# A change to a kernel

A Trainium2 kernel in Tile. Each change is traced through the code before it is run; then its result is given, and at the end why.

## The inputs

From the reference program:

~~~python
D_MODEL = 1024
BATCH = 1
SEQ = 128
DEPTH = 1
DEC_BATCH = 1
DEC_SEQ = 512
PAST_LEN = 128
GRID_W = 64
NA_HEADS = 8
HEAD_DIM = 64
NA_WIDTH = NA_HEADS * HEAD_DIM
WIN_R = 8
WIN_C = 16
ROPE_BASE = 10000.0
DN_HEADS = 8
DN_DK = 64
DN_DV = 64
DN_QK_WIDTH = DN_HEADS * DN_DK
DN_V_WIDTH = DN_HEADS * DN_DV
DN_CONV_CH = 2 * DN_QK_WIDTH + DN_V_WIDTH
CONV_W = 5
CHUNK = 64
D_FF = 4 * D_MODEL
N_MOD = 6
EPS = 1e-6
NEG_INF = -1e30
IN_SIZES = (NA_WIDTH, NA_WIDTH, NA_WIDTH, DN_CONV_CH, 2 * DN_HEADS, 2 * DN_HEADS, DN_V_WIDTH, D_MODEL, D_MODEL)
IN_COLS = 3 * NA_WIDTH + DN_CONV_CH + 4 * DN_HEADS + DN_V_WIDTH + 2 * D_MODEL
kernel_name = 'neighbourhood_deltanet_flow_step'
_drawn_inputs = setup_inputs
def setup_inputs(seed: int = 0) -> dict:
    key = jax.random.key(seed)
    ks = jax.random.split(key, 24)
    f32 = jnp.float32
    def nrm(k, shape, s):
        return jax.random.normal(k, shape, f32) * s
    dt = jnp.exp(jax.random.uniform(ks[16], (DEPTH, 2, DN_HEADS), f32, math.log(1e-3), math.log(1e-1)))
    return {
        'x_prompt': nrm(ks[0], (BATCH, SEQ, D_MODEL), 1.0),
        'x_sample': nrm(ks[1], (DEC_BATCH, DEC_SEQ, D_MODEL), 1.0),
        'c': nrm(ks[2], (DEC_BATCH, D_MODEL), 1.0),
        'cache_na_k': nrm(ks[3], (DEC_BATCH, DEPTH, NA_HEADS, PAST_LEN, HEAD_DIM), 1.0),
        'cache_na_v': nrm(ks[4], (DEC_BATCH, DEPTH, NA_HEADS, PAST_LEN, HEAD_DIM), 1.0),
        'state_delta': nrm(ks[5], (DEC_BATCH, DEPTH, 2, DN_HEADS, DN_DK, DN_DV), DN_DK ** -0.5),
        'c_ctx': nrm(ks[6], (D_MODEL,), 1.0),
        'w_ada': nrm(ks[7], (DEPTH, D_MODEL, N_MOD * D_MODEL), 0.5 * D_MODEL ** -0.5),
        'b_ada': nrm(ks[8], (DEPTH, N_MOD * D_MODEL), 0.02),
        'norm_pre1': 1.0 + nrm(ks[9], (DEPTH, D_MODEL), 0.05),
        'norm_post1': 1.0 + nrm(ks[10], (DEPTH, D_MODEL), 0.05),
        'norm_pre2': 1.0 + nrm(ks[11], (DEPTH, D_MODEL), 0.05),
        'norm_post2': 1.0 + nrm(ks[12], (DEPTH, D_MODEL), 0.05),
        'w_in': nrm(ks[13], (DEPTH, D_MODEL, IN_COLS), D_MODEL ** -0.5),
        'conv_w': nrm(ks[14], (DEPTH, CONV_W, DN_CONV_CH), CONV_W ** -0.5),
        'a_log': jnp.log(jax.random.uniform(ks[15], (DEPTH, 2, DN_HEADS), f32, 1.0, 16.0)),
        'dt_bias': dt + jnp.log(-jnp.expm1(-dt)),
        'dn_norm': 1.0 + nrm(ks[17], (DEPTH, DN_DV), 0.05),
        'na_rpb': nrm(ks[18], (DEPTH, NA_HEADS, 2 * WIN_R - 1, 2 * WIN_C - 1), 0.02),
        'w_ao': nrm(ks[19], (DEPTH, NA_WIDTH, D_MODEL), NA_WIDTH ** -0.5),
        'w_do': nrm(ks[20], (DEPTH, DN_V_WIDTH, D_MODEL), DN_V_WIDTH ** -0.5),
        'w_out': nrm(ks[21], (DEPTH, D_MODEL, D_MODEL), D_MODEL ** -0.5),
        'w_ff1': nrm(ks[22], (DEPTH, D_MODEL, D_FF), D_MODEL ** -0.5),
        'w_ff2': nrm(ks[23], (DEPTH, D_FF, D_MODEL), D_FF ** -0.5),
    }
def setup_inputs(seed=0):
    import zlib
    import numpy as np
    out = dict(_drawn_inputs(seed))
    spreads = {}
    factors = {'norm_post1': 3.523,
     'norm_pre2': 3.638,
     'norm_post2': 4.072,
     'dn_norm': 3.936,
     'na_rpb': 200.0,
     'cache_na_k': 2.699}
    for name, (base, spread) in spreads.items():
        noise = np.random.default_rng([zlib.crc32(name.encode()), seed]).standard_normal(out[name].shape)
        drawn = base * np.exp(spread * noise) if base else spread * noise
        out[name] = __import__('jax').numpy.asarray(drawn.astype(out[name].dtype))
    for name, factor in factors.items():
        out[name] = (out[name] * factor).astype(out[name].dtype)
    return out
~~~

## The kernel

This version passes the check below. Parts that the changes do not touch are left out, as marked.

~~~python
from contextlib import ExitStack
import numpy as np
import concourse.bass as bass
import concourse.tile as tile
from concourse import mybir
from concourse._compat import with_exitstack
F32 = mybir.dt.float32
F32R = mybir.dt.float32r
BF16 = mybir.dt.bfloat16
I32 = mybir.dt.int32
AF = mybir.ActivationFunctionType
ALU = mybir.AluOpType
AX = mybir.AxisListType
PSUM = bass.MemoryType.PSUM
P = 128
D = 1024
KT = 8
T = 640
HP = 4
EPS = 1e-6
NEG = -1e30
TILES = [(0, 128), (128, 128), (256, 128), (384, 128), (512, 128)]
HALVES = [(0, 320), (320, 320)]
FILL = ("qv", "vqmqmqmqmqmqmqmgmgagagagagagagaggagggggg")
PAIRS = [(0, 0), (1, 4), (2, 3), (3, 2), (4, 1)]
_CW = {}
# ... lines 27 to 29 left out
    same = (p[:, None] // 64) == (p[None, :] // 64)
# ... lines 31 to 54 left out
    res = []
    for i, parts in enumerate(packs):
# ... lines 57 to 72 left out
    for half, pp in ((0, pos // 64), (1, pos % 64)):
# ... lines 74 to 81 left out
def body(ctx: ExitStack, tc: tile.TileContext, I, O, dbg=None):
    nc = tc.nc
    dbg = dbg or {}
    V, S, G, PE = nc.vector, nc.scalar, nc.gpsimd, nc.tensor
# ... lines 86 to 88 left out
    cpool = ctx.enter_context(tc.tile_pool(name="cpool", bufs=1))
    wpool = ctx.enter_context(tc.tile_pool(name="wpool", bufs=4))
    pp = ctx.enter_context(tc.tile_pool(name="pp", bufs=2, space=PSUM))
    def ps_mm():
        return pp.tile([P, 512], F32, tag="mm", name="ps_mm", bufs=2)
    def ps_tp():
        return pp.tile([P, 512], F32, tag="tp", name="ps_tp", bufs=2)
    def ps_tb():
        return pp.tile([P, 512], F32, tag="tb", name="ps_tb", bufs=1)
# ... lines 98 to 105 left out
    def C(n):
        i, o, w = _CW[n]
        return cst[i][:, o : o + w]
# ... lines 109 to 115 left out
    def newton_rsqrt(pool, x, n, tag, post=1.0):
        y = pool.tile([P, n], F32, tag=tag + "y", name=tag + "y")
        t = pool.tile([P, n], F32, tag=tag + "t", name=tag + "t")
        i = pool.tile([P, n], I32, tag=tag + "i", name=tag + "i")
        V.tensor_scalar(i, x.bitcast(I32), 1, None, op0=ALU.logical_shift_right)
        V.tensor_scalar(y.bitcast(I32), i, -1.0, float(0x5F3759DF), op0=ALU.mult, op1=ALU.add)
        for it in range(3):
            V.scalar_tensor_tensor(t, y, -0.5, y, op0=ALU.mult, op1=ALU.mult)
            V.tensor_tensor(t, t, x, op=ALU.mult)
            V.scalar_tensor_tensor(y, t, 1.5, y, op0=ALU.add, op1=ALU.mult)
        if post != 1.0:
            V.tensor_scalar(y, y, post, None, op0=ALU.mult)
        return y
# ... lines 129 to 131 left out
    raw3 = [None, 0]
    def load_raw(src, pool=None, tag="raw"):
        if raw3[0] and tag == "raw":
            raw3[1] += 1
            if raw3[1] % 3 == 0:
                pool, tag = (raw3[0], 1), "raw3"
        pool = pool or (rawp if tag == "raw" else (wpool, 4))
        raw = pool[0].tile([P, 1024], F32, tag=tag, name="raw", bufs=pool[1])
        with tc.issue_after(behind[0]) if behind else ExitStack():
            lastd[0] = nc.sync.dma_start(raw, src).ins
        return raw
    def split(raw, kt, n, pool=None, eng=V):
        pool = pool or wpool
        hi = pool.tile([P, 1024], F32R, tag="whi", name="whi")
        lo = pool.tile([P, 1024], F32R, tag="wlo", name="wlo")
        S.copy(hi, raw)
        eng.tensor_tensor(lo, raw, hi.bitcast(F32), op=ALU.subtract)
        return [x.rearrange("p (k n) -> p k n", k=kt) for x in (hi, lo)]
    def load_w(src, kt, n, pool=None, eng=V):
        return split(load_raw(src), kt, n, pool, eng)
    def load_tok(src, n, pool=None):
        kt = 1024 // n
        res = []
        for i in range(src.shape[-1] // 1024):
            hi, lo = load_w(src[:, i * 1024 : i * 1024 + 1024], kt, n, pool)
            res += [(hi[:, j], lo[:, j]) for j in range(kt)]
        return res
    def mm3(out, pairs):
        n = len(pairs)
        for i, (ah, al, bh, bl) in enumerate(pairs):
            PE.matmul(out, ah, bh, start=(i == 0), stop=False)
            PE.matmul(out, ah, bl, start=False, stop=False)
            PE.matmul(out, al, bh, start=False, stop=(i == n - 1))
    csl = cpool.tile([P, KT, 32], F32, tag="csl", name="csl")
    b_ada = cpool.tile([P, 48], F32, tag="b_ada", name="b_ada")
    npre = cpool.tile([P, 16], F32, tag="npre", name="npre")
    mod1 = cpool.tile([P, 2, 8, 2], F32, tag="mod1", name="mod1")
    mod2 = cpool.tile([P, 2, 8, 2], F32, tag="mod2", name="mod2")
    g_d = tc.dram_tile([2, 2, D], F32, name="g_d")
    with tc.tile_pool(name="small0", bufs=1) as sp0:
        c2 = sp0.tile([P, 16], F32, tag="c2", name="c2")
        nc.scalar.dma_start(c2, I["c2"])
        nc.scalar.dma_start(b_ada, I["b_ada_c"])
        nc.scalar.dma_start(npre, I["norm_pre_c"])
        th0 = sp0.tile([P, 16], F32, tag="th0", name="th0")
        S.activation(th0, c2, AF.Tanh, scale=0.5)
        V.memset(csl, 0.0)
# ... lines 179 to 186 stand in the diff
            PE.matmul(ps[32 * g : 32 * g + 32, :256], csl[:, k, :], raws[k // 4][:, g, :],
                      start=(k < 4), stop=(k >= 4), tile_position=(0, 32 * g))
        rows = pool.tile([P, 256], F32, tag="gth", name="adarow", bufs=3)
        S.copy(rows, ps[:, :256])
        return rows
    def ada_cols(rows, kk, dst, bcol, nsel, pool):
        pc = ps_mm()
        for i in range(2):
            PE.matmul(pc[:, 2 * i : 2 * i + 2], rows[:, i * 128 : i * 128 + 128], C("sel"), start=True, stop=True)
        V.tensor_scalar(dst[:, 0, kk], pc[:, 0:2], b_ada[:, bcol + kk : bcol + kk + 1], None, op0=ALU.add)
# ... lines 197 to 208 stand in the diff
    def gate_bcast(which, pool):
        gB = pool.tile([P, 2, D], F32, tag="gB", name="gB", bufs=1)
        for r in range(2):
            nc.scalar.dma_start(gB[:, r], g_d[which, r : r + 1, :].to_broadcast([P, D]))
        return gB
    hctx = ExitStack()
    hpool = hctx.enter_context(tc.tile_pool(name="hpool", bufs=1))
    hhi = hpool.tile([P, KT, T], F32R, tag="hhi", name="hhi")
    hlo = hpool.tile([P, KT, T], F32R, tag="hlo", name="hlo")
    gctx = ExitStack()
    gp = gctx.enter_context(tc.tile_pool(name="gp", bufs=3, side="right", reuse_waits="tile"))
    rctx = ExitStack()
    tk = rctx.enter_context(tc.tile_pool(name="tk", bufs=1))
    ba = tk.tile([P, 5, 32], F32, tag="ba", name="ba")
    kqS = tk.tile([P, 2, HP, 644], F32, tag="kqS", name="kqS")
    kt = tk.tile([P, 5, 512], F32, tag="kt", name="kt")
# ... lines 225 to 229 left out
    SX = tk.tile([P, 10, 5, 8], F32, tag="SX", name="SX")
    rq2 = tk.tile([P, 10, 8], F32, tag="rq2", name="rq2")
    z_d = tc.dram_tile([P, 5, 512], F32, name="z_d")
    qk_d = tc.dram_tile([HP, 2, P, T], F32, name="qk_d")
    v_d = tc.dram_tile([5, P, 512], F32, name="v_d")
    vs_d = tc.dram_tile([2, 5, P, 512], F32, name="vs_d")
# ... lines 236 to 238 left out
    cv = cvx.enter_context(tc.tile_pool(name="cv", bufs=1, side="right", reuse_waits="tile"))
# ... lines 240 to 245 left out
    with tc.tile_pool(name="xp", bufs=1, side="right") as xp:
# ... lines 247 to 251 left out
        with tc.manual_schedule(engines={mybir.EngineType.SP}):
# ... lines 253 to 280 left out
            for kk in range(KT + AHEAD):
# ... lines 282 to 292 left out
                for r, sl in ((0, slice(0, 128)), (1, slice(128, 640))):
                    S.activation(hhi[:, k, sl], xT[k][:, sl], AF.Identity,
                                 scale=mod1[:, 1, k, r : r + 1], bias=mod1[:, 0, k, r : r + 1])
# ... lines 296 to 298 left out
                for t in range(5):
                    a, w = TILES[t]
                    ah, al, bh, bl = hhi[:, k, a : a + w], hlo[:, k, a : a + w], zh[:, k % 2], zl[:, k % 2]
# ... lines 302 to 310 left out
    def tok_pairs(t, w):
        a, n = TILES[t]
        return [(hhi[:, k, a : a + n], hlo[:, k, a : a + n], *w[k]) for k in range(KT)]
    def feat_pairs(whi, wlo, half):
        a, w = HALVES[half]
        return [(whi[:, k], wlo[:, k], hhi[:, k, a : a + w], hlo[:, k, a : a + w]) for k in range(KT)]
# ... lines 317 to 320 left out
        ps = zps[t]
        zz = cv.tile([P, 512], F32, tag="zz", name="zz", bufs=2)
        zt = cv.tile([P, 512], F32, tag="zt", name="zt", bufs=2)
        S.activation(zt, ps, AF.Tanh, scale=0.5)
        V.scalar_tensor_tensor(zz, zt, 1.0, ps, op0=ALU.add, op1=ALU.mult)
        G.tensor_tensor(zz, zz, dnw, op=ALU.mult)
# ... lines 327 to 331 left out
    for half in range(2):
        a, w = HALVES[half]
        ps = ps_mm()
# ... lines 335 to 341 left out
    ps = ps_mm()
# ... lines 343 to 352 left out
    V.tensor_scalar(t1, t1, 1.0, None, op0=ALU.add)
# ... lines 354 to 356 left out
    S.activation(t2, t2, AF.Exp, scale=-1.0)
    V.tensor_scalar(t3, t2, 2.0, None, op0=ALU.add)
    V.reciprocal(t3, t3)
    V.tensor_tensor(t2, t2, t3, op=ALU.mult)
    V.tensor_tensor(t3, t2, t2, op=ALU.mult)
# ... lines 362 to 364 left out
        V.tensor_tensor(po, po, t3, op=ALU.mult)
        V.tensor_scalar(po, po, 2.0 / n, None, op0=ALU.add)
    V.tensor_tensor(po, po, t2, op=ALU.mult)
    V.scalar_tensor_tensor(po, t1, 0.0, po, op0=ALU.max, op1=ALU.add)
# ... lines 369 to 381 left out
    for hq in range(2):
        hs = slice(64 * hq, 64 * hq + 64)
# ... lines 384 to 412 left out
    cb = cbx.enter_context(tc.tile_pool(name="cb", bufs=1, side="right", reuse_waits="tile"))
# ... lines 414 to 425 left out
    o, _ = _CW["h0"][1:]
    halves2 = cst[1][:, o + 127 : o + 129]
    for x in range(3):
        sT = (kqS[:, 1], kqS[:, 0], vT)[x]
        pss = ps_tb() if x == 0 else None
        for hp in range(HP):
# ... lines 432 to 468 left out
        if x < 2:
            s4 = cb.tile([P, 40], F32, tag="s4", name="s4")
            V.tensor_scalar(s4, ss.rearrange("p t h -> p (t h)") if x else pss[:, :40], 4 * EPS, None, op0=ALU.add)
            rs = newton_rsqrt(cb, s4, 40, "l2", post=(0.0625 if x == 0 else 1.0)).rearrange("p (t h) -> p t h", t=5)
# ... lines 473 to 486 left out
            for par in range(2):
                sl = slice(64 * par, 64 * par + 64)
# ... lines 489 to 494 left out
    od_d = tc.dram_tile([HP, P, T], F32, name="od_d")
    o_d = tc.dram_tile([5, P, 512], F32, name="o_d")
    gt_d = tc.dram_tile([16, P, T], F32, name="gt_d")
    dctx = ExitStack()
    dpx = ExitStack()
    dp = dpx.enter_context(tc.tile_pool(name="dp", bufs=1, side="right", reuse_waits="tile"))
    dn = dctx.enter_context(tc.tile_pool(name="dn", bufs=1, reuse_waits="tile"))
    rawp[:] = [gp, 2]
    kx = tk.tile([P, 2, 640], F32, tag="xa1", name="kx")
    KQb = [[dn.tile([P, 512], F32, tag=f"KQ{d}{i}", name=f"KQ{d}{i}") for d in range(2)] for i in range(2)]
    KQb.append([kx.rearrange("p a c -> p (a c)")[:, 512 * d : 512 * d + 512] for d in range(2)])
    YZb = [[dn.tile([P, 512], F32, tag=f"YZ{d}{i}", name=f"YZ{d}{i}") for i in range(2)] for d in range(2)]
# ... lines 507 to 509 left out
    def bch(ap):
        return ap.unsqueeze(2).to_broadcast([P, 8, 64])
    def h8(ap):
        return ap.rearrange("p (h d) -> p h d", h=8)
    def tmp(name):
        return dp.tile([P, 512], F32, tag="tmp", name=name, bufs=2)
    def transpose4(src, out, ps=None):
        ps = ps_tp() if ps is None else ps
        for hp in range(HP):
            PE.transpose(ps[:, hp * 128 : hp * 128 + 128], src[:, hp * 128 : hp * 128 + 128], ident)
        S.copy(out.rearrange("p a b -> p (a b)"), ps)
    def decay(rl, neg, ps, scale=1.0):
        PE.matmul(ps, rl[0:30, 0:128], rl[0:30, 128:640], start=True, stop=False)
        PE.matmul(h8(ps), idb, negb[:, neg].unsqueeze(1).to_broadcast([P, 8, 64]), start=False, stop=True)
        Dm = tmp("Dm")
        S.activation(Dm, ps, AF.Exp, scale=scale)
        return Dm
    def hq_view(ap):
        return ap.rearrange("p (a q d) -> p q a d", a=4, q=2)
    HS = [slice(0, 64), slice(64, 128)]
    def grams(m):
        res = [ps_tp().rearrange("p (i a d) -> p i a d", i=2, a=4) for hq in range(2)]
        for hp in range(HP):
            for par in range(2):
                a = TS[m] + 64 * par
                for hq, hs in enumerate(HS):
                    PE.matmul(res[hq][HS[par], :, hp], kqS[hs, 0, hp, a : a + 64], kqS[hs, :, hp, a : a + 64], start=True, stop=True)
        return res
    QD = [slice(32 * i, 32 * i + 32) for i in range(4)]
    seen = set()
# ... lines 540 to 546 stand in the diff
            nc.gpsimd.dma_start(rls[d][6:30, 0:128], aj_d[5 * d + m].rearrange("a h t -> (a h) t"))
# ... lines 548 to 559 stand in the diff
                hc = slice(64 * h, 64 * h + 64)
                S.activation(DB[:, hc], Dm[:, hc], AF.Copy, scale=bp[:, m, 8 * d + h : 8 * d + h + 1])
            if d == 1:
                yield
                Dm = decay(rls[1], 1, ps_tb())
            if gr is None or mf != mb:
                if known:
                    gr = [gst[d][:, hq] for hq in range(2)]
                else:
                    gr = grams(m)
# ... lines 570 to 608 stand in the diff
            for qd in range(4):
                c0 = h * 64 + 32 * (qd % 2)
                PE.matmul(pg_[QD[qd], u * 32 : u * 32 + 32], U[32 * qd : 32 * qd + 16, d, c0 : c0 + 32],
                          Zp[32 * qd : 32 * qd + 16, u], start=True, stop=True, tile_position=(32 * qd, 32 * qd))
        Gm = dp.tile([P, 16, 32], F32, tag="Gm", name="Gm")
        S.copy(flat(Gm), pg_)
        yield
        pc_ = ps_tp()
        for u in range(16):
            for qd in range(4):
                PE.matmul(pc_[QD[qd], u * 32 : u * 32 + 32], Gm[QD[qd], u], Yp[QD[qd], u], start=True, stop=True,
                          tile_position=(32 * qd, 32 * qd))
        V.tensor_tensor(Yp[:, :, 16:32], Yp[:, :, 16:32], pc_.rearrange("p (u c) -> p u c", u=16)[:, :, 16:32], op=ALU.subtract)
        Zp = dp.tile([P, 16, 32], F32, tag="Zq", name="Zq")
        V.transpose(flat(Zp), flat(Yp))
        yield
        pg2 = ps_tb()
        for u in range(16):
            d, h = u // 8, u % 8
            for par in range(2):
                r1, r2 = QD[2 * par], QD[2 * par + 1]
                PE.matmul(pg2[r2, u * 32 : u * 32 + 32], U[r1, d, h * 64 + 32 : h * 64 + 64], Zp[r1, u], start=True, stop=True,
                          tile_position=(64 * par, 64 * par + 32))
        Gm = dp.tile([P, 16, 32], F32, tag="Gm", name="Gm")
        for par in range(2):
            r2 = QD[2 * par + 1]
            S.copy(flat(Gm)[r2], pg2[r2])
        yield
        pc2 = ps_tp()
        for h in range(8):
            for par in range(2):
                r1, r2 = QD[2 * par], QD[2 * par + 1]
                PE.matmul(pc2[r1, h * 32 : h * 32 + 32], Gm[r2, h], Yp[r2, h], start=True, stop=True,
# ... lines 642 to 648 stand in the diff
            S.copy(h8(YZ[1])[QD[qd], :, c0 : c0 + 32], Zp[QD[qd], 8:16])
        for par in range(2):
# ... lines 651 to 664 stand in the diff
        St = st[0]
        hv = halves(si, m)
        ts = [h[0] for h in hv]
        fx = [SX[:, si, i] for i in range(5)]
        def bhq(f, hq):
            return f[:, hq::2].unsqueeze(2).to_broadcast([P, 4, 64])
        if St is not None:
            ps = [ps_st(2 * hq).rearrange("p (i a d) -> p i a d", i=2, a=4) for hq in range(2)]
            for i in range(2):
                for hp in range(HP):
                    for d in range(2):
# ... lines 676 to 685 stand in the diff
        for h in range(8):
            hc = slice(h * 64, h * 64 + 64)
            for d in range(2):
                PE.matmul(pv[ts[d], hc], pr["YZ"][d][ts[d], hc], r[ts[d], hc], start=True, stop=True)
        if not last:
            vd = dn.tile([P, 512], F32, tag="vd", name="vd", bufs=1)
# ... lines 692 to 713 stand in the diff
            for hp in range(HP):
                for hq, hs in enumerate(HS):
                    hc = slice(128 * hp + 64 * hq, 128 * hp + 64 * hq + 64)
                    for d in range(2):
                        PE.matmul(pS[d][hs, hp], kt[ts[d], m[d], hc], vd[ts[d], hc], start=True, stop=True)
            for d in range(2):
                if St is not None:
                    V.tensor_tensor(Sn[:, d], Sn[:, d], pS[d], op=ALU.add)
                else:
                    S.copy(Sn[:, d], pS[d])
            st[0] = Sn
        o1 = ps_st(1)
        for h in range(8):
            hc = slice(h * 64, h * 64 + 64)
            for d in range(2):
                PE.matmul(o1[ts[d], hc], pr["KQD"][d][ts[d], hc], vn[ts[d], hc], start=True, stop=True)
        if not first:
            V.tensor_tensor(ot, ot, o1, op=ALU.add)
        elif St is not None:
            V.tensor_tensor(ot, qS, o1, op=ALU.add)
        else:
# ... lines 735 to 899 stand in the diff
    rctx.close()
    lctx = ExitStack()
    mctx = ExitStack()
    mb = mctx.enter_context(tc.tile_pool(name="mb", bufs=1, reuse_waits="tile"))
    brh = [None, mb.tile([P, HP, T], F32R, tag="aoh", name="aoh")][::-1]
    brl = [None, mb.tile([P, HP, T], F32R, tag="aol", name="aol")][::-1]
    dop = mb.tile([P, KT, T], F32, tag="dop", name="dop")
    mg = mctx.enter_context(tc.tile_pool(name="mg", bufs=1, reuse_waits="tile"))
    mcx = ExitStack()
    mc = mcx.enter_context(tc.tile_pool(name="mc", bufs=1, reuse_waits="tile"))
    with (
        tc.tile_pool(name="at0", bufs=2, side="right", reuse_waits="tile") as at0,
        tc.tile_pool(name="at", bufs=2, side="right", reuse_waits="tile") as at,
    ):
        def load_vw(hp):
            vw = at.tile([P, 4, 2, 256], F32, tag="vw", name="vw", bufs=1)
            for b in range(4):
                for kt in range(2):
                    nc.scalar.dma_start(vw[:, b, kt], v_rc[4 * kt : 4 * kt + 4, W0[b] : W0[b] + 32, hp * 128 : hp * 128 + 256])
# ... lines 919 to 935 left out
        for hp in range(HP):
            if hp == 2:
                vw = load_vw(2)
            qk = []
# ... lines 940 to 962 left out
            for b in range(5):
# ... lines 964 to 978 left out
                for hq, ps in enumerate(sps):
                    h = 2 * hp + hq
                    st = at.tile([P, 8], F32, tag="st", name="st", bufs=4)
                    pr = at.tile([P, 384], F32, tag="pr", name="pr", bufs=3)
# ... lines 983 to 1026 left out
        for _ in range(n):
# ... lines 1028 to 1033 left out
        for hp in range(HP):
# ... lines 1035 to 1074 left out
    with (
        octx,
        tc.tile_pool(name="woB", bufs=5, side="right", reuse_waits="tile") as woB,
        tc.tile_pool(name="my", bufs=2, reuse_waits="tile") as my,
# ... lines 1079 to 1121 left out
    fa = lctx.enter_context(tc.tile_pool(name="ffa", bufs=1, reuse_waits="tile"))
# ... lines 1123 to 1163 left out
        def prod(raw, B, ps, first=True):
# ... lines 1165 to 1176 left out
        def add(out, a, ps):
            for s in range(2):
                V.tensor_tensor(out[:, s], a[:, s], ps[s], op=ALU.add)
        def done(out, op=ALU.min):
# ... lines 1181 to 1197 left out
        G.tensor_tensor(S2, A12, S2, op=ALU.add)
# ... lines 1199 to 1206 left out
    def fsplit(hi, lo, x, eng=V, neg=False):
# ... lines 1208 to 1214 left out
        for (fh, th), x in c.items():
# ... lines 1216 to 1218 left out
        res = {"pr": fprompt(c, [fa.tile([P, 4, 128], F32R, tag="pr" + n, name="pr" + n, bufs=2) for n in "hl"])}
# ... lines 1220 to 1253 left out
        def prod(name, w, ps, dst, first=True, new=False):
# ... lines 1255 to 1276 left out
        G.tensor_tensor(T2, B21, T2, op=ALU.add)
# ... lines 1278 to 1284 left out
    tpl = tctx.enter_context(tc.tile_pool(name="tpl", bufs=1, side="right", reuse_waits="tile"))
# ... lines 1286 to 1315 left out
    with tc.tile_pool(name="fin", bufs=2, side="right", reuse_waits="tile") as fin_:
        gB2 = gate_bcast(1, fin_)
        w = {(kh, nh): split(w2_raw(7, kh, nh), 2, 512) for nh in range(2) for kh in range(2)}
        for blk in (None, (0, 0), (1, 0), (0, 1), (1, 1)):
# ... lines 1320 to 1371 left out
    a["w_ada"] = tiles(wa, KT, 256)
# ... lines 1373 to 1382 left out
    a["w_v"] = tiles(w[:, 1024:1536], KT, 256)
    qk = np.stack([w[:, 0:512].reshape(D, 4, 128), w[:, 512:1024].reshape(D, 4, 128)], 2).reshape(D, 1024)
    a["w_qk"] = tiles(qk, KT, 128)
    gt = np.stack([w[:, 3616:4640].reshape(D, 8, 128), w[:, 4640:5664].reshape(D, 8, 128)], 2).reshape(D, 2048)
    a["w_gate"] = tiles(gt, KT, 128)
# ... lines 1388 to 1392 left out
    st = i["state_delta"][0, 0]
# ... lines 1394 to 1402 left out
    kr, kc = np.arange(256) // 32, np.arange(256) % 32
    for v, (c0, w0) in enumerate(((0, 0), (16, 8), (48, 32))):
        col = c0 + qc
        cs = np.clip(col - 8, 0, 48)
# ... lines 1407 to 1418 left out
    arrays, I, O = {}, {}, {}
    for n, v in a.items():
        arrays[f"in_{n}_dram"] = v
        I[n] = nc.dram_tensor(f"in_{n}_dram", v.shape, mybir.dt.from_np(v.dtype), kind="ExternalInput").ap()
    for n, s in _OUT.items():
        O[n] = nc.dram_tensor(f"out_{n}_dram", s, F32, kind="ExternalOutput").ap()
# ... lines 1425 to 1428 left out
    kc = np.asarray(r["out_kc_dram"]).reshape(HP, 2, 64, 128).transpose(0, 1, 3, 2).reshape(1, 1, 8, 128, 64)
    vc = np.asarray(r["out_vc_dram"]).reshape(128, 8, 64).transpose(1, 0, 2).reshape(1, 1, 8, 128, 64)
    st = np.asarray(r["out_st_dram"]).reshape(2, 64, 8, 64).transpose(0, 2, 1, 3).reshape(1, 1, 2, 8, 64, 64)
# ... lines 1432 to 1438 left out
~~~

## The check

Each version is built for the chip and then run in the instruction-level simulator with its race detector on. The run must end, and the outputs must be finite and agree with the reference within bounds. A version can fail by a data race, a semaphore race, a deadlock, NaN or inf, wrong values, a read of memory that it has not written, or a refusal by the build. The simulator fills memory that was never written with NaN and refuses most reads of bytes that still belong to an earlier tile. Tile gives a tile its slot at its first write; tiles of one tag take their slots in the order in which the code first writes them, while other ready work may be reordered; a deadlock over slots is found when the kernel is built.

## Change 1, to the kernel above

~~~diff
--- before.py
+++ after.py
@@ -179,8 +179,9 @@
         V.scalar_tensor_tensor(th0, th0, 1.0, c2, op0=ALU.add, op1=ALU.mult)
         V.tensor_scalar(csl[:, :, 0:2], th0.rearrange("p (k r) -> p k r", r=2), 0.5, None, op0=ALU.mult)
     def ada_rows(c, pool):
-        raws = [load_raw(I["w_ada"][c, :, i * 1024 : i * 1024 + 1024], tag=t).rearrange("p (k n) -> p k n", k=4)
-                for i, t in enumerate(("whi", "wlo") if pool is gp else ("raw", "raw"))]
+        raws = [load_raw(I["w_ada"][c, :, i * 1024 : i * 1024 + 1024]).rearrange("p (k n) -> p k n", k=4) for i in range(2)]
+        return ada_mul(raws, pool)
+    def ada_mul(raws, pool):
         ps = ps_mm()
         for k in range(KT):
             g = k % 4
@@ -197,12 +198,9 @@
         t = pool.tile([P, 2], F32, tag="adat", name="adat", bufs=2)
         V.tensor_scalar(t, pc[:, 2:4], b_ada[:, bcol + 8 + kk : bcol + 9 + kk], 1.0, op0=ALU.add, op1=ALU.add)
         V.tensor_scalar(dst[:, 1, kk], t, npre[:, nsel * 8 + kk : nsel * 8 + kk + 1], None, op0=ALU.mult)
-    def ada_gate(rows, which, j, pool):
+    def ada_gate(rows, which, j, pool, gb, gn):
         pc = ps_mm()
         PE.matmul(pc[:2, :256], C("sel"), rows, start=True, stop=True)
-        gb, gn = [pool.tile([2, 256], F32, tag="gth", name="gbn", bufs=3) for i in range(2)]
-        for i, x in enumerate((gb, gn)):
-            nc.sync.dma_start(x, I["gate_c"][which, j, i])
         V.tensor_tensor(gb, gb, pc[:2, :256], op=ALU.add)
         V.tensor_tensor(gb, gb, gn, op=ALU.mult)
         nc.sync.dma_start(g_d[which, :, j * 256 : j * 256 + 256], gb)
@@ -540,7 +538,9 @@
     gr_d = tc.dram_tile([4, P, 1024], F32, name="gr_d")
     def prep(mf, mb, buf):
         U = dp.tile([P, 2, 512], F32, tag="U", name="U", bufs=2)
-        KQD = []
+        KQD = [KQb[buf % 3][d] for d in range(2)]
+        pr = dict(KQD=KQD)
+        prs.append(pr)
         gr = None
         for d, m in ((0, mf), (1, mb)):
             nc.gpsimd.dma_start(rls[d][0:6, 128:640], ai_d[5 * d + m].rearrange("a b h t -> (a b) (h t)"))
@@ -548,12 +548,14 @@
         gst = [dp.tile([P, 2, 2, 4, 64], F32, tag="gst", name="gst", bufs=2) for d in range(2)]
         for d, m in ((0, mf), (1, mb)):
             if m in seen:
-                nc.scalar.dma_start(gst[d].rearrange("p q i a d -> p (q i a d)"), gr_d[m - 1])
+                nc.sync.dma_start(gst[d].rearrange("p q i a d -> p (q i a d)"), gr_d[m - 1])
         yield
+        def times(out, i, D, d):
+            for hq in range(2):
+                V.tensor_tensor(hq_view(out)[:, hq], gr[hq][:, i], hq_view(D)[:, hq], op=ALU.mult)
         for d, m in ((0, mf), (1, mb)):
             known = m in seen
-            if not known:
-                seen.add(m)
+            seen.add(m)
             Dm = decay(rls[d], 2 * d, ps_tb(), 1.0 - 2 * d)
             DB = tmp("DB")
             for h in range(8):
@@ -570,39 +572,19 @@
                     if mf != mb:
                         for hq in range(2):
                             S.copy(gst[d][:, hq], gr[hq])
-                        nc.scalar.dma_start(gr_d[m - 1], gst[d].rearrange("p q i a d -> p (q i a d)"))
-            for hq in range(2):
-                V.tensor_tensor(hq_view(U[:, d])[:, hq], gr[hq][:, 0], hq_view(DB)[:, hq], op=ALU.mult)
-            kq = KQb[buf % 3][d]
-            for hq in range(2):
-                V.tensor_tensor(hq_view(kq)[:, hq], gr[hq][:, 1], hq_view(Dm)[:, hq], op=ALU.mult)
-            KQD.append(kq)
-            if d == 0:
-                yield
-        U5 = U.rearrange("p d (h b c) -> p b (d h) c", h=8, b=4)
-        Ud = dp.tile([P, 16, 16], F32, tag="Ud", name="Ud")
-        V.tensor_scalar(Ud, U5[:, 0], C("blk")[:, 0:1], None, op0=ALU.mult)
-        for b in range(1, 4):
-            V.scalar_tensor_tensor(Ud, U5[:, b], C("blk")[:, b : b + 1], Ud, op0=ALU.mult, op1=ALU.add)
-        V.tensor_tensor(Ud, Ud, C("s16").unsqueeze(1).to_broadcast([P, 16, 16]), op=ALU.mult)
-        Y = dp.tile([P, 16, 16], F32, tag="Yd", name="Yd")
-        V.tensor_copy(Y, C("i16").unsqueeze(2).to_broadcast([P, 16, 16]))
-        for q in range(15, 0, -1):
-            w = 16 - q
-            tq = dp.tile([P, 16, 16], F32, tag="tq", name="tq")
-            V.stream_shuffle(tq[:, q:, :].rearrange("p c u -> p (c u)"), Y[:, q:, :].rearrange("p c u -> p (c u)"),
-                             [q] * 16 + [16 + q] * 16)
-            V.tensor_tensor(tq[:, q:, :], tq[:, q:, :], Ud[:, :, q].unsqueeze(1).to_broadcast([P, w, 16]), op=ALU.mult)
-            V.tensor_tensor(Y[:, q:, :], Y[:, q:, :], tq[:, q:, :], op=ALU.subtract)
-        yield
-        Yp = dp.tile([P, 16, 32], F32, tag="Yp", name="Yp", bufs=2)
-        Yx = Y.rearrange("p c u -> p u c")
-        for b in range(2):
-            V.tensor_scalar(Yp[:, :, 16 * b : 16 * b + 16], Yx, C("blk2")[:, b : b + 1], None, op0=ALU.mult)
-        Zp = dp.tile([P, 16, 32], F32, tag="Zp", name="Zp")
+                        nc.sync.dma_start(gr_d[m - 1], gst[d].rearrange("p q i a d -> p (q i a d)"))
+            def rest(d=d, Dm=Dm, DB=DB):
+                times(U[:, d], 0, DB, d)
+                times(KQD[d], 1, Dm, d)
+                if d == 1:
+                    el = eliminate(U)
+                    pr["Yp"], pr["Zp"] = next(el)
+                    elims.append(el)
+            later(0, "post", rest)
+            yield
         flat = lambda t: t.rearrange("p u c -> p (u c)")
-        V.transpose(flat(Zp), flat(Yp))
-        yield
+        assert pr["Yp"][1], "not yet eliminated"
+        Yp, Zp = pr["Yp"][0], pr["Zp"]
         pg_ = ps_tb()
         for u in range(16):
             d, h = u // 8, u % 8
@@ -642,7 +624,7 @@
                           tile_position=(64 * par + 32, 64 * par))
                 PE.matmul(pc2[r2, h * 32 : h * 32 + 32], Yp[r2, 8 + h], Gm[r2, 8 + h], start=True, stop=True,
                           tile_position=(64 * par + 32, 64 * par + 32))
-        YZ = [YZb[d][buf % 2] for d in range(2)]
+        pr["YZ"] = YZ = [YZb[d][buf % 2] for d in range(2)]
         for qd in range(4):
             c0 = 32 * (qd % 2)
             V.tensor_copy(h8(YZ[0])[QD[qd], :, c0 : c0 + 32], Yp[QD[qd], 0:8])
@@ -651,14 +633,39 @@
             r1, r2 = QD[2 * par], QD[2 * par + 1]
             S.activation(h8(YZ[0])[r1, :, 32:64], pc2[r1, :256].rearrange("p (h c) -> p h c", h=8), AF.Copy, scale=-1.0)
             S.activation(h8(YZ[1])[r2, :, 0:32], pc2[r2, :256].rearrange("p (h c) -> p h c", h=8), AF.Copy, scale=-1.0)
-        prs.append(dict(YZ=YZ, KQD=KQD))
+    def eliminate(U):
+        Yp = dp.tile([P, 16, 32], F32, tag="Yp", name="Yp", bufs=2)
+        Zp = dp.tile([P, 16, 32], F32, tag="Zp", name="Zp")
+        done = [Yp, False]
+        U5 = U.rearrange("p d (h b c) -> p b (d h) c", h=8, b=4)
+        Ud = dp.tile([P, 16, 16], F32, tag="Ud", name="Ud")
+        V.tensor_scalar(Ud, U5[:, 0], C("blk")[:, 0:1], None, op0=ALU.mult)
+        for b in range(1, 4):
+            V.scalar_tensor_tensor(Ud, U5[:, b], C("blk")[:, b : b + 1], Ud, op0=ALU.mult, op1=ALU.add)
+        V.tensor_tensor(Ud, Ud, C("s16").unsqueeze(1).to_broadcast([P, 16, 16]), op=ALU.mult)
+        Y = dp.tile([P, 16, 16], F32, tag="Yd", name="Yd")
+        V.tensor_copy(Y, C("i16").unsqueeze(2).to_broadcast([P, 16, 16]))
+        yield done, Zp
+        for q in range(15, 0, -1):
+            w = 16 - q
+            tq = dp.tile([P, 16, 16], F32, tag="tq", name="tq")
+            V.stream_shuffle(tq[:, q:, :].rearrange("p c u -> p (c u)"), Y[:, q:, :].rearrange("p c u -> p (c u)"),
+                             [q] * 16 + [16 + q] * 16)
+            V.tensor_tensor(tq[:, q:, :], tq[:, q:, :], Ud[:, :, q].unsqueeze(1).to_broadcast([P, w, 16]), op=ALU.mult)
+            V.tensor_tensor(Y[:, q:, :], Y[:, q:, :], tq[:, q:, :], op=ALU.subtract)
+            yield
+        Yx = Y.rearrange("p c u -> p u c")
+        for b in range(2):
+            V.tensor_scalar(Yp[:, :, 16 * b : 16 * b + 16], Yx, C("blk2")[:, b : b + 1], None, op0=ALU.mult)
+        V.transpose(Zp.rearrange("p u c -> p (u c)"), Yp.rearrange("p u c -> p (u c)"))
+        done[1] = True
     def halves(si, m):
         a = si % 2
         return [(slice(64 * a, 64 * a + 64), m[0]), (slice(64 - 64 * a, 128 - 64 * a), m[1])]
     def rhs(si, m):
         r = dn.tile([P, 512], F32, tag="r", name="r", bufs=2)
         for d, (sl, mm) in enumerate(halves(si, m)):
-            nc.gpsimd.dma_start(r[sl], vs_d[d, mm, sl])
+            nc.sync.dma_start(r[sl], vs_d[d, mm, sl])
         return r
     def step(si, n, r, st, first, last=False):
         m = PAIRS[n]
@@ -676,10 +683,18 @@
                         a = TS[m[d]] + ts[d].start
                         for hq, hs in enumerate(HS):
                             PE.matmul(ps[hq][ts[d], i, hp], kqS[hs, i, hp, a : a + 64], St[hs, d, hp], start=True, stop=True)
+            qS = dn.tile([P, 512], F32, tag="qS", name="qS", bufs=1)
+            for h in range(8):
+                hold[1] = S.activation(qS[:, 64 * h : 64 * h + 64], ps[h % 2][:, 1, h // 2], AF.Copy, scale=fx[3][:, h : h + 1]).ins
             kS = dn.tile([P, 512], F32, tag="kS", name="kS", bufs=1)
             for hq in range(2):
                 V.tensor_tensor(hq_view(kS)[:, hq], ps[hq][:, 0], bhq(fx[2], hq), op=ALU.mult)
             hold[0] = V.tensor_tensor(r, r, kS, op=ALU.subtract).ins
+        ot = dn.tile([P, 512], F32, tag="ot", name="ot", bufs=2)
+        if not first:
+            for sl, mm in hv:
+                nc.sync.dma_start(ot[sl], o_d[mm, sl])
+        if St is not None:
             yield
         pr = prs[n]
         pv = ps_st(1)
@@ -692,22 +707,14 @@
             V.tensor_tensor(h8(vd), h8(pv), bch(fx[1]), op=ALU.mult)
         vn = dn.tile([P, 512], F32, tag="vn", name="vn", bufs=1)
         V.tensor_tensor(h8(vn), h8(pv), bch(fx[0]), op=ALU.mult)
-        if St is not None:
-            qS = dn.tile([P, 512], F32, tag="qS", name="qS", bufs=1)
-            for h in range(8):
-                S.activation(qS[:, 64 * h : 64 * h + 64], ps[h % 2][:, 1, h // 2], AF.Copy, scale=fx[3][:, h : h + 1])
         if not last:
             Sn = dn.tile([P, 2, HP, 64], F32, tag="S", name="S", bufs=2)
             if St is not None:
                 for d in range(2):
                     for hp in range(HP):
                         S.activation(Sn[:, d, hp], St[:, d, hp], AF.Copy, scale=EgS[:, si, d, hp : hp + 1])
-        ot = dn.tile([P, 512], F32, tag="ot", name="ot", bufs=2)
-        if not first:
-            for sl, mm in hv:
-                nc.scalar.dma_start(ot[sl], o_d[mm, sl])
-            if St is not None:
-                hold[1] = G.tensor_tensor(ot, ot, qS, op=ALU.add).ins
+        if not first and St is not None:
+            V.tensor_tensor(ot, ot, qS, op=ALU.add)
         yield
         if not last:
             pS = [ps_st(2 * d)[:, :256].rearrange("p (a d) -> p a d", a=4) for d in range(2)]
@@ -735,165 +742,217 @@
             S.copy(ot, o1)
         if first:
             for sl, mm in hv:
-                nc.scalar.dma_start(o_d[mm, sl], ot[sl])
+                later(0, "end", lambda mm=mm, sl=sl: nc.sync.dma_start(o_d[mm, sl], ot[sl]))
         else:
-            fin.append(finish_o(ot, hv, fx[4], rq2[:, si]))
+            finish_o(ot, hv, fx[4], rq2[:, si])
     def finish_o(ot, hv, rq, rq2):
-        fz = dn.tile([P, 512], F32, tag="kS", name="fz")
-        S.activation(fz, ot, AF.Square)
-        s8 = dn.tile([P, 8], F32, tag="fs8", name="fs8", bufs=2)
-        V.tensor_reduce(s8, h8(fz), axis=AX.X, op=ALU.add)
-        V.tensor_tensor(s8, s8, rq2, op=ALU.mult)
-        V.tensor_scalar(s8, s8, EPS, None, op0=ALU.add)
-        rs = newton_rsqrt(dn, s8, 8, "fo")
-        V.tensor_tensor(rs, rs, rq, op=ALU.mult)
         zt = dn.tile([P, 512], F32, tag="fzt", name="fzt")
         for sl, mm in hv:
-            nc.scalar.dma_start(zt[sl], z_d[sl, mm])
-        G.tensor_tensor(h8(zt), h8(zt), bch(rs), op=ALU.mult)
-        V.tensor_tensor(ot, ot, zt, op=ALU.mult)
-        for _ in range(4):
-            yield
-        oT = dn.tile([P, HP, 128], F32, tag="fzt", name="oT")
-        transpose4(ot, oT)
-        for sl, mm in hv:
-            a = TILES[mm][0]
-            nc.scalar.dma_start(od_d[:, :, a + sl.start : a + sl.stop].rearrange("a p t -> p a t"), oT[:, :, sl])
-    def fill_v(c):
-        w = load_tok(I["w_v"][c], 256)
-        cs = slice(c * 256, c * 256 + 256)
-        for t in range(5):
-            ps = ps_mm()
-            mm3(ps[:, :256], tok_pairs(t, w))
-            vv = gp.tile([P, 320], F32, tag="gth", name="vv")
-            S.copy(vv[:, :256], ps[:, :256])
-            nc.gpsimd.dma_start(v_d[t, :, cs], vv[:, :256])
-            if t == 0:
-                nc.gpsimd.dma_start(O["vc"][:, cs], vv[:, :256])
-            yield
-    def fill_qk(i):
-        hp, mi = i // 2, i % 2
-        whi, wlo = load_w(I["w_qk"][i], KT, 128)
-        for half in range(2):
-            ps = ps_mm()
-            mm3(ps[:, :320], feat_pairs(whi, wlo, half))
-            vv = gp.tile([P, 320], F32, tag="gth", name="qk")
-            S.activation(vv, ps[:, :320], AF.Copy, scale=(-0.125 if mi == 0 else 1.0))
-            nc.gpsimd.dma_start(qk_d[hp, mi, :, half * 320 : half * 320 + 320], vv)
-            if mi == 1 and half == 0:
-                nc.gpsimd.dma_start(O["kc"][hp], vv[:, 0:128])
-            yield
-    def fill_gate(j):
-        whi, wlo = load_w(I["w_gate"][j], KT, 128)
-        for half in range(2):
-            th = gp.tile([P, 320], F32, tag="gth", name="gth")
-            ps = ps_mm()
-            mm3(ps[:, :320], feat_pairs(whi, wlo, half))
-            S.activation(th, ps[:, :320], AF.Tanh, scale=0.5)
-            nc.gpsimd.dma_start(gt_d[j, :, half * 320 : half * 320 + 320], th)
-            yield
-    def fill_mod(i):
-        rows = ada_rows(8 + i, gp)
-        yield lambda: ada_cols(rows, i, mod2, 24, 1, gp)
-    def fill_ada(i):
-        rows = ada_rows(16 + i, gp)
-        yield lambda: ada_gate(rows, i // 4, i % 4, gp)
-    def dense(kinds):
-        cnt = cnts
-        fns = dict(v=fill_v, q=fill_qk, g=fill_gate, m=fill_mod, a=fill_ada)
-        late = None
+            nc.sync.dma_start(zt[sl], z_d[sl, mm])
+        def squares():
+            fz = dn.tile([P, 512], F32, tag="kS", name="fz")
+            S.activation(fz, ot, AF.Square)
+            later(0, "end", lambda: norms(fz))
+        def norms(fz):
+            s8 = dn.tile([P, 8], F32, tag="fs8", name="fs8", bufs=2)
+            V.tensor_reduce(s8, h8(fz), axis=AX.X, op=ALU.add)
+            V.tensor_tensor(s8, s8, rq2, op=ALU.mult)
+            V.tensor_scalar(s8, s8, EPS, None, op0=ALU.add)
+            rs = newton_rsqrt(dn, s8, 8, "fo")
+            V.tensor_tensor(rs, rs, rq, op=ALU.mult)
+            later(1, "end", lambda: product(rs))
+        def product(rs):
+            V.tensor_tensor(h8(zt), h8(zt), bch(rs), op=ALU.mult)
+            V.tensor_tensor(ot, ot, zt, op=ALU.mult)
+            later(1, "mid", turned)
+        def turned():
+            oT = dn.tile([P, HP, 128], F32, tag="fzt", name="oT")
+            transpose4(ot, oT)
+            later(0, "end", lambda: store(oT))
+        def store(oT):
+            for sl, mm in hv:
+                a = TILES[mm][0]
+                nc.sync.dma_start(od_d[:, :, a + sl.start : a + sl.stop].rearrange("a p t -> p a t"), oT[:, :, sl])
+        later(1, "mid", squares)
+    class Unit:
+        def __init__(self, ch, i):
+            self.ch, self.i, self.extra = ch, i, []
+            self.src = I[dict(v="w_v", q="w_qk", g="w_gate")[ch]][i]
+        def load(self):
+            self.raw = [load_raw(self.src[:, b * 1024 : b * 1024 + 1024]) for b in range(self.src.shape[-1] // 1024)]
+        def cast(self):
+            self.w = [[wpool.tile([P, 1024], F32R, tag=t, name=t) for t in ("whi", "wlo")] for _ in self.raw]
+            for raw, (hi, lo) in zip(self.raw, self.w):
+                S.copy(hi, raw)
+        def sub(self):
+            for raw, (hi, lo) in zip(self.raw, self.w):
+                V.tensor_tensor(lo, raw, hi.bitcast(F32), op=ALU.subtract)
+            kt = 4 if self.ch == "v" else 8
+            self.w = [[x.rearrange("p (k n) -> p k n", k=kt) for x in w] for w in self.w]
+        def group(self, g):
+            if self.ch == "v":
+                return tok_pairs(g, [(w[0][:, j], w[1][:, j]) for w in self.w for j in range(4)]), 256
+            return feat_pairs(*self.w[0], g), 320
+        def out(self, g, ps, n):
+            ch, i = self.ch, self.i
+            y = gp.tile([P, 320], F32, tag="gth", name="gth")[:, :n]
+            if ch == "g":
+                S.activation(y, ps, AF.Tanh, scale=0.5)
+                to = [(gt_d[i, :, g * 320 : g * 320 + 320], n)]
+            elif ch == "v":
+                S.copy(y, ps)
+                to = [(v_d[g, :, i * 256 : i * 256 + 256], n)]
+                if g == 0:
+                    to.append((O["vc"][:, i * 256 : i * 256 + 256], n))
+            else:
+                hp, mi = i // 2, i % 2
+                S.activation(y, ps, AF.Copy, scale=(-0.125 if mi == 0 else 1.0))
+                to = [(qk_d[hp, mi, :, g * 320 : g * 320 + 320], n)]
+                if mi == 1 and g == 0:
+                    to.append((O["kc"][hp], 128))
+            for t, w in to:
+                later(0, "end", lambda t=t, w=w: nc.sync.dma_start(t, y[:, :w]))
+        def run(self):
+            for g in range(5 if self.ch == "v" else 2):
+                pairs, n = self.group(g)
+                ps = ps_mm()[:, :n]
+                for k, (ah, al, bh, bl) in enumerate(pairs):
+                    PE.matmul(ps, ah, bh, start=(k == 0), stop=False)
+                    PE.matmul(ps, ah, bl, start=False, stop=False)
+                    PE.matmul(ps, al, bh, start=False, stop=(k == KT - 1))
+                    if k == KT - 1:
+                        self.out(g, ps, n)
+                    yield 3 * n / 2400
+        def load_extra(self):
+            self.raws = [[load_raw(I["w_ada"][c, :, b * 1024 : b * 1024 + 1024], tag=t).rearrange("p (k n) -> p k n", k=4)
+                          for b, t in enumerate(("whi", "wlo"))] for _, _, c in self.extra]
+        def run_extra(self):
+            for (ch, i, c), raws in zip(self.extra, self.raws):
+                rows = ada_mul(raws, gp)
+                if ch == "m":
+                    later(1, "mid", lambda: ada_cols(rows, i, mod2, 24, 1, gp))
+                else:
+                    gn = gp.tile([2, 256], F32, tag="gth", name="gbn", bufs=3)
+                    gb = dn.tile([2, 256], F32, tag="gb", name="gb")
+                    for j, x in enumerate((gb, gn)):
+                        nc.sync.dma_start(x, I["gate_c"][i // 4, i % 4, j])
+                    later(1, "mid", lambda: ada_gate(rows, i // 4, i % 4, gp, gb, gn))
+                yield 0.9
+    def units(kinds):
+        res = []
         for ch in kinds:
-            i = cnt[ch]
-            cnt[ch] += 1
-            for new in fns[ch](i):
-                if late:
-                    late()
-                late = new
-                yield
-        if late:
-            late()
+            i = cnts[ch]
+            cnts[ch] += 1
+            if ch in "ma":
+                res[-1].extra.append((ch, i, (8 if ch == "m" else 16) + i))
+            else:
+                res.append(Unit(ch, i))
+        return res
     cnts = dict.fromkeys("vqgma", 0)
-    prs, fin = [], []
+    prs, elims, plan = [], [], {}
     hold = [None, None]
     now = [0]
-    def due(slots):
-        return tc.high_priority(offset=20000 - 200 * (now[0] + slots))
-    def ahead(slots, *gens):
-        with due(slots):
-            for g in gens:
+    def later(slots, phase, f):
+        plan.setdefault((now[0] + slots, phase), []).append(f)
+    def do(phase):
+        for f in plan.pop((now[0], phase), ()):
+            f()
+    for u in units(FILL[0]):
+        u.load()
+        u.cast()
+        u.sub()
+        for _ in u.run():
+            do("end")
+    raw3[0] = dn
+    us = units(FILL[1])
+    us[0].load()
+    us[1].load()
+    us[0].cast()
+    us[0].sub()
+    us[2].load()
+    us[0].raws = []
+    def dense():
+        for j, u in enumerate(us):
+            if j + 1 < len(us):
+                us[j + 1].load_extra()
+            if j + 3 < len(us):
+                us[j + 3].load()
+            if j + 1 < len(us):
+                us[j + 1].cast()
+                later(0, "end", us[j + 1].sub)
+            yield from u.run()
+            yield from u.run_extra()
+    E_ = mybir.EngineType
+    with tc.manual_schedule(engines={E_.PE, E_.DVE, E_.Activation, E_.SP}):
+        stream = dense()
+        def slot(*parts, elim=0, us=2.8):
+            for g in parts:
                 next(g, None)
-    for _ in dense(FILL[0]):
-        pass
-    with tc.manual_schedule(engines={mybir.EngineType.PE}):
-        units = dense(FILL[1])
-        fins = []
-        def slot(*parts):
-            for slots, g in parts:
-                ahead(slots, g)
-            fins.extend(fin)
-            fin.clear()
-            for f in fins:
-                ahead(4, f)
-            ahead(0, units)
+            do("mid")
+            t = 0
+            while t < us:
+                c = next(stream, None)
+                if c is None:
+                    break
+                t += c
+            do("end")
+            for _ in range(elim):
+                while elims and next(elims[0], 0) == 0:
+                    elims.pop(0)
+            do("post")
             now[0] += 1
+            return t > 0
         preps = [prep(*PAIRS[n], n) for n in range(5)]
         none = iter(())
-        raw3[0] = dn
-        for n in (0, 1):
-            ahead(1, preps[n])
-            for i in range(3):
-                slot(((1, 1, 8)[i], preps[n]))
-            if n == 0:
-                ahead(5, preps[n])
+        next(preps[0])
+        next(preps[1])
         for _ in range(3):
-            slot()
+            slot(preps[0], us=3.2)
         for _ in range(3):
-            slot((1, preps[0]))
+            slot(preps[1], elim=4, us=3.2)
+        slot(elim=4, us=3.2)
+        for _ in range(3):
+            slot(preps[0], elim=3)
         st = [None]
-        with due(0):
-            r = rhs(0, PAIRS[0])
+        r = rhs(0, PAIRS[0])
         for n in range(5):
             P0, P1, P2 = [preps[i] if i < 5 else none for i in (n, n + 1, n + 2)]
             s_ = step(2 * n, n, r, st, n <= 2)
             if n == 0:
-                slot((1, P0))
+                slot(P0, elim=1)
             else:
-                slot((1, s_), (1, P0))
-            ahead(2, P2)
-            ahead(6, P1)
-            slot((1, P2))
-            slot((1, s_))
-            with due(3):
-                r = rhs(2 * n + 1, PAIRS[n])
-            if n != 3:
-                slot((1, P2))
-            slot((1, s_), (8, P2))
+                slot(s_, P0, elim=1)
+            next(P2, None)
+            slot(P2, elim=2)
+            r = rhs(2 * n + 1, PAIRS[n])
+            slot(s_, elim=1)
+            slot(P2, elim=2)
+            slot(s_, P2)
             s_ = step(2 * n + 1, n, r, st, 0 < n <= 2, n == 4)
-            slot((1, s_))
-            slot((1, P1))
-            slot((1, s_))
+            slot(s_, elim=2)
+            slot(P1, elim=3)
             if n < 4:
-                with due(3):
-                    r = rhs(2 * n + 2, PAIRS[n + 1])
-            slot((1, P1))
-            slot((1, s_))
-            slot((1, P1))
+                r = rhs(2 * n + 2, PAIRS[n + 1])
+            slot(s_, elim=2)
             if n == 0:
                 so, si_ = [x.rearrange("(e k) (a q v) -> q k e a v", e=2, q=2, v=64) for x in (O["st"], I["state"])]
+                S0 = dn.tile([P, 2, HP, 64], F32, tag="S", name="S0", bufs=2)
                 for d in range(2):
                     for hq, hs in enumerate(HS):
-                        nc.scalar.dma_start(so[hq, :, d], st[0][hs, d])
-                st[0] = dn.tile([P, 2, HP, 64], F32, tag="S", name="S0", bufs=2)
+                        nc.sync.dma_start(S0[hs, d], si_[hq, :, d])
+            slot(P1, elim=2)
+            slot(s_, elim=1)
+            if n == 0:
                 for d in range(2):
                     for hq, hs in enumerate(HS):
-                        nc.scalar.dma_start(st[0][hs, d], si_[hq, :, d])
+                        nc.sync.dma_start(so[hq, :, d], st[0][hs, d])
+                st[0] = S0
+            slot(P1, elim=3)
             if n == 3:
                 dpx.close()
         raw3[0] = None
-        for _ in range(5):
-            slot()
-    for _ in units:
-        pass
+        while slot() or plan:
+            pass
     dump("od", od_d)
     behind.clear()
     dctx.close()
~~~

### Trace

1. The hunks in order.
 - `ada_rows` is split into a load and `ada_mul`.
 - `ada_gate` takes `gb` and `gn` from its caller.
 - `prep` sets `KQD` early and appends `pr` at once. The `gst` DMAs move to `nc.sync`. The products on `U` and `KQD` go into `rest`, run through `later(0, "post", rest)`.
 - The elimination moves into a generator `eliminate` (tags `Yp` with 2 slots; `Zp`, `Ud`, `Yd`, `tq` without `bufs`).
 - `rhs` moves to `nc.sync`.
 - `step` moves `qS` and the `ot` load earlier.
 - `finish_o` becomes a chain of callbacks.
 - `Unit`, `units`, `later`, `do`, `dense` and `slot` replace the fill functions.
 - `manual_schedule` now covers PE, DVE, Activation and SP.

2. What the order means. With four engines in manual order, each runs its instructions as traced. Data dependences point backwards in the trace. The forward hazard is a slot: when all slots of its tag are held, a tile's first write needs an earlier tile of its tag released, and a release depends on all accessors of that tile. So for each tag the question is whether an old tile's last access is traced before the new tile's first write.

3. `FILL[1]` and extras. The string gives v, seven `qm`, one `gm`, seven `ga`, `g`, `ga`, six `g`: 16 g, 8 m, 8 a, and with `FILL[0]` 8 q and 2 v. Each unit has at most one extra, so the late-bound `rows` and `i` in `run_extra`'s lambdas still hold their values at the next slot's "mid". `us[0].raws = []` covers the v unit.

4. Raw slots. `us[0]` takes counts 1 and 2 (two "raw"), `us[1]` count 3 ("raw3"), `us[2]` count 4, after `us[0].sub()`. At j=0 `us[3]` takes count 5 and at j=1 `us[4]` takes count 6, "raw3", whose `us[1].sub` was run at the end of the first slot. The old reads precede each load. For "whi", four slots hold the extra and the cast of two consecutive units; the fifth comes after the first is consumed. This ring closes.

5. "gth", three slots. A q or g step counts 0.4, so a group counts 3.2. After `run_extra` yields 0.9, no eighth step fits before the slot ends, so no `y` is written between `rows`/`gn` and the next "mid". Stores of `y` are traced at "end", before a fourth tile. No forward wait appears.

6. Segments of `prep`. The first `yield` ends segment 1. For d=0 the loop runs to its closing `yield` (segment 2). For d=1 the inner `yield` ends segment 3, and the rest of d=1, including `later(0, "post", rest)`, is segment 4. Segments 5 to 8 are the matmul stages. `next(preps[0])` and `next(preps[1])` take both first segments.

7. Does `gr`, held until "post", block a "tp" bank? `grams` takes both banks, and `transpose4` in `turned` takes one at "mid". Step 1's `finish_o` leads to `turned` in the slot that gives `preps[3]` its segment 2. There m=3 is already in `seen`, so `gr` comes from `gst` in SBUF. Later `turned` calls meet no grams. That place closes.

8. "tmp", two slots. d=0 writes `Dm` and `DB`, both read at the same slot's "post". d=1 writes a pair, then after the inner yield a second `Dm` in the slot of the first, whose readers were the `DB` activations. This closes too.

9. Now `eliminate`. One `next` runs to `yield done, Zp`, having written `Ud` and `Y`; then come fifteen trips, q = 15 to 1, each ended by `yield`; the sixteenth further `next` writes `Yp` and `Zp` and ends. In `slot`, `while elims and next(elims[0], 0) == 0` takes one column per count, since `None == 0` is false, and pops at exhaustion.

10. The opening by hand, with `now` from 0.
 - Slots 0, 1, 2: `slot(preps[0], us=3.2)`, segments 2, 3, 4, `elim` 0. At slot 2's "post", `rest` for d=1 runs `el = eliminate(U)` and `next(el)`: Ud0 and Yd0 are written.
 - Slot 3: `slot(preps[1], elim=4, ...)`, segment 2; q = 15 to 12 of prep 0.
 - Slot 4: segment 3; q = 11 to 8.
 - Slot 5: segment 4 of `preps[1]` registers its d=1 `rest`. The `elim` loop comes first, q = 7 to 4. Then `do("post")` calls `eliminate(U)` for prep 1 and its first `next`.
 - Slot 6: `slot(elim=4, us=3.2)`: q = 3, 2, 1 of prep 0, then its finish.

 So prep 1's generator starts while prep 0's still has three columns left.

11. Which slots does that start need? It writes `V.tensor_scalar(Ud, U5[:, 0], ...)` into a tile from `dp.tile([P, 16, 16], F32, tag="Ud", name="Ud")`. There is no `bufs`, and the pool is `tile_pool(name="dp", bufs=1, ...)`, so "Ud" has one slot. "Yd" likewise has one, written by `V.tensor_copy(Y, ...)`. Ud0's remaining reads are `Ud[:, :, q]` for q = 3, 2, 1 in slot 6, and Yd0 is also read by the two `Yp` writes there. All are VectorE instructions traced after Ud1's first write, which is also VectorE. VectorE is in the manual set, so the columns cannot be moved ahead of it.

12. The cycle: Ud1's first write waits for Ud0's release; the release waits for q = 3, 2, 1; these stand behind Ud1's write on the same queue. The Trainium skill's PSUM page states that the VectorE queue is strict FIFO, so nothing overtakes the blocked write at run time either. Can the count be off by enough to escape? Prep 0 would need 16 advances by the end of slot 5's `elim` loop; it gets 3 × 4 = 12. Even one outstanding column suffices. The two `U` slots do not help, as `Ud` and `Yd` are separate tags.

13. The other overlaps, briefly. Prep 1's sixteen advances are 1 + 9 in slots 6 to 9, then 1, 2, 1, 2 at n=0, ending in the fourth slot, before prep 2's start in the fifth. Prep 2's are 2+3+2+2+1+3 = 13, then 1 and 2 at n=1, ending in the second slot, before prep 3's start. Preps 3 and 4 repeat that. Only the prologue overlaps two eliminations. The assert `pr["Yp"][1]` holds for prep 0 at slot 7, its sixteenth advance having been traced in slot 6, so tracing gets past it.

14. `S0` takes Sn0's slot after step 1's middle segment, its last reader; the `so` stores read Sn1 before step 2 replaces it. `fz` in "kS", `zt`/`oT` in "fzt" and `ot` are each released before their next write. No other fault appears in these.

15. Forecast. The one-slot "Ud" (and "Yd") tag is claimed by prep 1 in slot 5 while VectorE still has prep 0's last three columns behind that write. It holds on every schedule, since VectorE's order is fixed, and a slot deadlock is found when the kernel is built, before any value is computed.

Verdict before the run: it deadlocks (chance of passing: 4 in 100).

### Result

The version deadlocked.

~~~text
DeadlockException: Deadlock detected!
Tile Ud_2593 (needed by I-2594, InstTensorScalarPtr from kernel.py::642) is waiting for a slot of tag 'Ud' (without tag= or offset=, a tile's tag is its name) of pool 'dp' (bufs=1); all of that tag's slots are held by Ud_2333.
If the tiles on a line above must be live at the same time, raise bufs= for their tag or give some of them another tag.
  line 1484, in kernel: with tile.TileContext(nc, schedule_with_timeline_sim=True) as tc:
~~~

## Trying a fix

Steps 10 to 12: `Ud_2593` (I-2594) is prep 1's, `Ud_2333` prep 0's, in the one slot of `dp`. Prep 0 needs 16 advances by slot 5, so `elim=6`. Step 6's two first segments also overwrite `rls` before prep 0's `decay`; `next(preps[1])` moves.

~~~diff
--- before.py
+++ after.py
@@ -906,9 +906,9 @@
         none = iter(())
         next(preps[0])
+        for _ in range(3):
+            slot(preps[0], us=3.2)
         next(preps[1])
         for _ in range(3):
-            slot(preps[0], us=3.2)
-        for _ in range(3):
-            slot(preps[1], elim=4, us=3.2)
+            slot(preps[1], elim=6, us=3.2)
         slot(elim=4, us=3.2)
         for _ in range(3):
~~~

Three slots of six cover prep 0's sixteen advances before slot 5's "post", so `Ud` and `Yd` are free without more memory. Prep 1 then finishes two slots earlier, at 4 + 9 + 1 + 2, after prep 0's last read of `Zp` in slot 7. Prep 0's `decay` calls now precede prep 1's `rls` writes. The remaining risk is another fault, in raw, "gth" or left-out allocations, that the deadlock hid. Chance of passing: 72 in 100.

The patched version passed the check.

The pass confirms that the prologue counts closed the deadlock. It does not test the two edits apart, so the `rls` overwrite is not proven; it rests on the left-out definition of `rls`. The patch cures the slot fault by order and keeps the change. It gives up the early `rls` DMAs of prep 1. Two slots each for `Ud` and `Yd` might also clear the deadlock, space unchecked, but would leave the order of the `rls` writes as it was; the patched version was not run on a chip.

## Why change 1 failed

The deciding rule comes from the code and the message: a one-slot tag gives its slot to a new tile only after every access of the old one, and VectorE follows traced order under `manual_schedule`.

In the kernel before the change the column loop stood in one segment of `prep` and the `Yp` writes that read `Y` in the next, and both were traced ahead of the next prep's elimination.

For `rls` the rule is that a read gets the last write traced before it. If `rls[d]` is one tile per direction, as its index suggests and the left-out lines would settle, both first segments taken together leave prep 1's pair in it when prep 0's `decay` reads it. Before the change prep 1's first segment came after prep 0's three `decay` calls. No run shows the wrong values.

On a chip. The build stops while the instructions are being ordered, so no program exists and nothing reaches a chip.

The trace in hindsight. The forecast was right, and steps 10 to 12 decided it. Recounted: 3 × 4 = 12 advances against 16; slot 6 traces q = 3, 2, 1, then the finish and, by the pop loop, prep 1's first column, the "1" of step 13's "1 + 9". Step 13's sums (10 + 6, then 13 + 3) agree with the `elim` arguments. Step 6 notes that both first segments are taken together but does not ask what becomes of `rls`, which both write before prep 0's `decay` reads it; if `rls[d]` is one tile, the deadlock would have hidden wrong values there. The pass of the patched version bears out the count for the prologue. It does not test step 6's order, which the patch also changed.

To carry over. When straight-line work becomes a generator advanced a few steps per slot on a manually ordered engine, count the advances made before each first write of a tile by the next generator, and check, tag by tag, that the last access of the tile whose slot it takes is traced before that write. Check likewise that no shared buffer is rewritten by the next generator before the earlier one has read it.
